# A change to a kernel

A Trainium2 kernel in raw Bass. Each change is traced through the code before it is run; then its result is given, and at the end why.

## The inputs

From the reference program:

~~~python
D_MODEL = 1024
BATCH = 1
SEQ = 1024
DEPTH = 2
GRID_W = 64
Q_BLOCK = 128
HEAD_DIM = 64
EPS = 1e-6
ROPE_THETA = 10000.0
A_HEADS = 8
A_KV_HEADS = 2
A_GROUPS = A_HEADS // A_KV_HEADS
A_Q = A_HEADS * HEAD_DIM
A_KV = A_KV_HEADS * HEAD_DIM
A_OUT = A_Q
B_HEADS = 8
B_NOPE = 64
B_ROPE = 32
B_V = 64
B_Q_LORA = 256
B_KV_LORA = 128
B_OUT = B_HEADS * B_V
C_HEADS = 16
C_KV_HEADS = 4
C_GROUPS = C_HEADS // C_KV_HEADS
C_Q = C_HEADS * HEAD_DIM
C_KV = C_KV_HEADS * HEAD_DIM
WINDOW = 128
EVEN_IN = A_Q + 2 * A_KV + A_OUT + B_Q_LORA + B_KV_LORA + B_ROPE + B_OUT
EVEN_MIX = A_OUT + B_OUT
ODD_IN = C_Q + 2 * C_KV + C_Q
ODD_MIX = C_Q
N_EVEN = (DEPTH + 1) // 2
N_ODD = DEPTH // 2
DEPTH_2 = 1
CHUNK = 64
D_MIX = D_MODEL
D_LRU = D_MIX // 2
LRU_BLOCKS = 8
LRU_BLOCK = D_LRU // LRU_BLOCKS
CONV_WIDTH = 4
LRU_C = 8.0
GLA_HEADS = 4
GLA_DV = (D_MIX - D_LRU) // GLA_HEADS
GLA_DK = GLA_DV // 2
GLA_K = GLA_HEADS * GLA_DK
GLA_V = GLA_HEADS * GLA_DV
GATE_RANK = 16
GATE_TAU = 16.0
def setup_inputs(seed=0):
    out = dict(first_inputs(seed))
    for name, value in second_inputs(seed + 1).items():
        if name != "x":
            out[name + "_2"] = value
    return out
def setup_inputs(seed=0):
    import zlib
    import numpy as np
    out = dict(_drawn_inputs(seed))
    spreads = {}
    factors = {'norm_w': 8.0,
     'a_q_norm': 8.0,
     'a_k_norm': 8.0,
     'b_q_lora_norm': 8.0,
     'b_kv_lora_norm': 8.0,
     'c_sink': 8.0,
     'norm1_2': 2.899,
     'lru_ba_2': 36.326,
     'lru_bi_2': 32.542,
     'gla_b_alpha_2': 8.0,
     'gla_norm_2': 6.818,
     'norm2_2': 4.29,
     'final_norm_2': 7.767,
     'conv_b_2': 3.217}
    for name, (base, spread) in spreads.items():
        noise = np.random.default_rng([zlib.crc32(name.encode()), seed]).standard_normal(out[name].shape)
        drawn = base * np.exp(spread * noise) if base else spread * noise
        out[name] = __import__('jax').numpy.asarray(drawn.astype(out[name].dtype))
    for name, factor in factors.items():
        out[name] = (out[name] * factor).astype(out[name].dtype)
    return out
~~~

## The kernel

This version passes the check below. Parts that the changes do not touch are left out, as marked.

~~~python
from contextlib import ExitStack
import numpy as np
import concourse.bass as bass
from concourse import mybir
F32 = mybir.dt.float32
F32R = mybir.dt.float32r
ALU = mybir.AluOpType
ACT = mybir.ActivationFunctionType
AX_X = mybir.AxisListType.X
P = 128
SEQ = 1024
DM = 1024
TT = SEQ // P
DT = DM // P
HALF = 512
HD = 64
EPS = 1e-6
GRID_W = 64
# ... lines 19 to 26 left out
D_FF = 2816
# ... lines 28 to 33 left out
def shape_constants():
# ... lines 35 to 51 left out
    row, col = tok // GRID_W, tok % GRID_W
# ... lines 53 to 55 left out
    at = angles(tok, B_ROPE)
# ... lines 57 to 65 left out
    at, where = 0, {}
# ... lines 67 to 70 left out
class Signal:
    def __init__(self, sem, known):
        self.sem, self.known, self.n, self.values = sem, known, 0, {}
    def up(self, *key, by=1):
        self.n += by
        self.values[key] = self.n
        return self.sem, by
    def landed(self, *key):
        return self.up(*key, by=16)
    def at(self, *key):
        return self.sem, (1 if self.known is None else self.known[key])
# ... lines 82 to 88 left out
    def up(self, *key):
        return self.chain.up(self.name, *key)
    def at(self, *key):
        return self.chain.at(self.name, *key)
def rows(i, n=P):
    return slice(i * n, (i + 1) * n)
def halves(h):
    return slice(h * HALF, (h + 1) * HALF)
def build(nc, d, where, known):
    pe, act, dve, pool, sp = nc.tensor, nc.scalar, nc.vector, nc.gpsimd, nc.sync
    ctx = ExitStack()
    signals = {}
    def signal(name):
        signals[name] = Signal(ctx.enter_context(nc.semaphore(name)), known[name] if known else None)
        return signals[name]
    BASE = 16512
    def place(name, kb, shape, dt=F32):
        return nc.alloc_sbuf_tensor_at(name, shape, dt, offset=BASE + int(kb * 1024))
# ... lines 107 to 109 left out
    ps = ctx.enter_context(nc.psum_tensor("ps", [P, 8, HALF], F32))
    def pair(b, r=slice(0, P)):
        return ps[r, b:b + 2, :].rearrange("p b n -> p (b n)")
# ... lines 113 to 118 left out
    MS, SR, RC, RC2 = (place(n, 1.125 + 0.03125 * i, [P, TT]) for i, n in enumerate(("MS", "SR", "RC", "RC2")))
# ... lines 120 to 123 left out
    NM, RS, RI, MX, ES = (place(n, 1.53125 + 0.03125 * i, [P, 4]) for i, n in enumerate(("NM", "RS", "RI", "MX", "ES")))
# ... lines 125 to 128 left out
    SM = place("SM", 2.5625, [P, 2, 3, TT])
    SLOPE = place("SLOPE", 2.75, [P, C_HEADS])
    SINK = place("SINK", 2.8125, [P, C_HEADS])
    NSINK = place("NSINK", 2.875, [P, C_HEADS])
    X = place("X", 3, [P, DT, SEQ])
    SQX = place("SQX", 35, [P, 3, SEQ])
    MIX = place("MIX", 79.5, [P, DT, SEQ])
    T1 = place("T1", 111.5, [P, 2, SEQ])
    WR = place("WR", 119.5, [P, 2, DT, P])
    WH = place("WH", 127.5, [P, 2, DT, P], F32R)
    WL = place("WL", 135.5, [P, 2, DT, P], F32R)
    HH = place("HH", 143.5, [P, DT, SEQ], F32R)
    HL = place("HL", 175.5, [P, DT, SEQ], F32R)
    class Stage:
# ... lines 143 to 150 stand in the diff
    tiles = []
    def tile(*args, **more):
        tiles.append(Tile(*args, **more))
        return len(tiles) - 1
    def cols(w, c0, m=P):
        v = w.rearrange("(k p) n -> p k n", p=P)
        return lambda dst: [(dst, v[:, :, c0:c0 + m])]
    w_loaded = [signal("w_loaded0"), signal("w_loaded1")]
    w_high, w_low, w_used = signal("w_high"), signal("w_low"), signal("w_used")
    ev_act, ev_dve = signal("ev_act"), signal("ev_dve")
    def evicted(t):
        return (ev_act if tiles[t].gone == "act" else ev_dve).at(t)
    def sp_weights(t):
        s, w = t % 2, tiles[t]
        if t >= 2:
            sp.wait_ge(*w_low.at(t - 2))
        for value in w.after() if w.after else ():
            sp.wait_ge(*value)
        for dst, src in w.pieces(WR[:, s, 0:w.kt, 0:w.m]):
            sp.dma_start(dst, src).then_inc(*w_loaded[s].landed(t))
    def act_high(t):
        s, w = t % 2, tiles[t]
        act.wait_ge(*w_loaded[s].at(t))
        if t >= 2:
            act.wait_ge(*w_used.at(t - 2))
        act.activation(WH[:, s, 0:w.kt, 0:w.m], WR[:, s, 0:w.kt, 0:w.m], ACT.Copy).then_inc(*w_high.up(t))
    def pool_low(t):
        s, w = t % 2, tiles[t]
        pool.wait_ge(*w_high.at(t))
        pool.tensor_tensor(WL[:, s, 0:w.kt, 0:w.m], WR[:, s, 0:w.kt, 0:w.m], WH[:, s, 0:w.kt, 0:w.m].bitcast(F32),
                           ALU.subtract).then_inc(*w_low.up(t))
    def pe_tile(t, high, low, made=None, beside=None):
        s, w = t % 2, tiles[t]
        pe.wait_ge(*w_low.at(t))
        if t >= 2:
            pe.wait_ge(*evicted(t - 2))
        for k in range(w.kt):
            if made:
                pe.wait_ge(*made(k))
            for n, (wt, x) in enumerate(((WH, high), (WH, low), (WL, high))):
                for h in range(2):
                    last = pe.matmul(ps[0:w.m, 2 * s + h, :], wt[:, s, k, 0:w.m], x[:, k, halves(h)],
                                     start=(k == 0 and n == 0), stop=(k == w.kt - 1 and n == 2))
            if k == w.kt - 1:
                last.then_inc(*w_used.up(t))
            if beside:
                beside(k)
    def act_evict(t, dst, func=ACT.Copy, scale=1.0):
        act.wait_ge(*w_used.at(t))
        act.activation(dst, pair(2 * (t % 2), slice(0, tiles[t].m)), func, scale=scale).then_inc(*ev_act.up(t))
    even_in, odd_in, second_in = d["even_w_in"][0], d["odd_w_in"][0], d["w_in_2"][0]
    EVEN_LAT = [tile(cols(even_in, E_CQ + i * P)) for i in range(3)]
    EVEN_V = tile(cols(even_in, E_V))
    EVEN_KR = tile(cols(even_in, E_KR, B_ROPE), m=B_ROPE)
    QK_ORDER = (4, 0, 1, 2, 3)
    EVEN_QK = [tile(cols(even_in, E_Q + i * P)) for i in QK_ORDER]
    EVEN_GATES = [tile(cols(even_in, c0 + i * P)) for i in range(4) for c0 in (E_GA, E_GB)]
    EVEN_PROJ = EVEN_LAT + [EVEN_V, EVEN_KR] + EVEN_QK + EVEN_GATES
    uq = d["b_w_uq"][0].rearrange("(k p) (h e) -> p k h e", p=P, e=B_NOPE + B_ROPE)
    def nope(i):
        def pieces(dst):
            v = dst.rearrange("p k (h e) -> p k h e", h=2)
            return [(v[:, k, :, :], uq[:, k, 2 * i:2 * i + 2, 0:B_NOPE]) for k in range(2)]
        return pieces
    def ropes(i):
        def pieces(dst):
            v = dst.rearrange("p k (h e) -> p k h e", h=4)
            return [(v[:, k, :, :], uq[:, k, 4 * i:4 * i + 4, B_NOPE:]) for k in range(2)]
        return pieces
    B_PARTS = [("n", 0), ("k", 0), ("r", 0), ("r", 1), ("n", 1), ("k", 1), ("n", 2), ("k", 2), ("n", 3), ("k", 3)]
    uk = d["b_w_uk"][0].rearrange("c h e -> c (h e)")
    B_PROJ = [tile(cols(uk, i * P), kt=1) if part == "k" else tile((nope if part == "n" else ropes)(i), kt=2)
              for part, i in B_PARTS]
    EVEN_OUT = [tile(cols(d["even_w_out"][0], i * P), gone="dve") for i in range(8)]
    ODD_GATES = [tile(cols(odd_in, O_G + i * P)) for i in range(8)]
    ODD_Q = [tile(cols(odd_in, O_Q + i * P)) for i in range(8)]
    ODD_KV = [tile(cols(odd_in, O_K + i * P)) for i in range(4)]
    ODD_OUT = [tile(cols(d["odd_w_out"][0], i * P), gone="dve") for i in range(8)]
    S_LRU = [tile(cols(second_in, S_LX + i * P)) for i in range(4)]
    S_Z16 = tile(cols(second_in, S_Z + 16 - P))
    S_KEY = [tile(cols(second_in, S_K + i * P)) for i in range(2)]
    S_VAL = [tile(cols(second_in, S_V + i * P)) for i in range(4)]
# ... lines 233 to 240 stand in the diff
        for i, t in enumerate(ts):
            if upto is None or t + 1 <= upto:
                act_high(t + 1)
            evict(i, t)
    sq_made, sq_summed = signal("sq_made"), signal("sq_summed")
    tok_summed, ms_made, sr_made, rc_made = signal("tok_summed"), signal("ms_made"), signal("sr_made"), signal("rc_made")
    spread_made, spread_turned = signal("spread_made"), signal("spread_turned")
    def act_square(n, f, buffer=None, gain=1.0, made=sq_made, summed=sq_summed, at=FIRST):
        buffer = buffer or at.sq
        if f >= 2:
            act.wait_ge(*summed.at(n, f - 2))
        act.activation(buffer[:, f % 2, :], at.x[:, f, :], ACT.Square, scale=gain).then_inc(*made.up(n, f))
    def dve_no_squares(n, buffer=SQX, summed=sq_summed):
        dve.memset(buffer[:, 2, :], 0.0).then_inc(*summed.up(n, -1))
    def dve_add_square(n, f, buffer=SQX, made=sq_made, summed=sq_summed):
        dve.wait_ge(*made.at(n, f))
        dve.wait_ge(*summed.at(n, f - 1))
        dve.tensor_tensor(buffer[:, 2, :], buffer[:, 2, :], buffer[:, f % 2, :], ALU.add).then_inc(*summed.up(n, f))
    def pe_token_sums(n, bank, buffer=SQX, summed=sq_summed):
        pe.wait_ge(*summed.at(n, DT - 1))
        for t in range(TT):
            last = pe.matmul(ps[:, bank, t:t + 1], buffer[:, 2, rows(t)], ONEC[:, 0:1], start=True, stop=True)
# ... lines 263 to 266 left out
    def dve_inverse_root(n, sums, out):
        dve.tensor_scalar(MS[:, :], sums, 1.0 / DM, EPS, ALU.mult, ALU.add).then_inc(*ms_made.up(n))
        dve.wait_ge(*sr_made.at(n))
        dve.reciprocal(out[:, :], SR[:, :]).then_inc(*rc_made.up(n))
    def dve_spread(n, rc, at=FIRST):
        dve.wait_ge(*rc_made.at(n))
        dve.tensor_copy(at.sq[:, 0, :].rearrange("p (t n) -> p t n", t=TT),
                        rc[:, :].unsqueeze(2).to_broadcast([P, TT, P])).then_inc(*spread_made.up(n))
    def pe_spread(n, at=FIRST):
        pe.wait_ge(*spread_made.at(n))
        for t in range(TT):
            last = pe.transpose(pair(6)[:, rows(t)], at.sq[:, 0, rows(t)], IDENT[:, :])
        last.then_inc(*spread_turned.up(n))
    n_scaled, n_high, n_low = signal("n_scaled"), signal("n_high"), signal("n_low")
    def dve_normalize(n, gain, shift, turned=None, at=FIRST):
        dve.wait_ge(*spread_turned.at(turned or n))
        for f in range(DT + 1):
            if f < DT:
                if f >= 2:
                    dve.wait_ge(*n_low.at(n, f - 2))
                dve.scalar_tensor_tensor(T1[:, f % 2, :], at.x[:, f, :], gain[:, f:f + 1], pair(6), ALU.mult,
                                         ALU.mult).then_inc(*n_scaled.up(n, f))
            if f:
                p = f - 1
                dve.wait_ge(*n_high.at(n, p))
                dve.scalar_tensor_tensor(at.low[:, p, :], T1[:, p % 2, :], shift[:, p:p + 1] if shift is not None else 0.0,
                                         at.high[:, p, :].bitcast(F32), ALU.add, ALU.subtract).then_inc(*n_low.up(n, p))
    def act_normalize(n, shift, at=FIRST):
        for f in range(DT):
            act.wait_ge(*n_scaled.at(n, f))
            act.activation(at.high[:, f, :], T1[:, f % 2, :], ACT.Identity,
                           bias=shift[:, f:f + 1] if shift is not None else 0.0).then_inc(*n_high.up(n, f))
    m_high, m_low = signal("m_high"), signal("m_low")
    def act_split_mix(n):
        for f in range(DT):
            act.activation(HH[:, f, :], MIX[:, f, :], ACT.Copy).then_inc(*m_high.up(n, f))
    def dve_split_mix(n):
        for f in range(DT):
            dve.wait_ge(*m_high.at(n, f))
            dve.tensor_tensor(HL[:, f, :], MIX[:, f, :], HH[:, f, :].bitcast(F32), ALU.subtract).then_inc(*m_low.up(n, f))
    def dve_residual(t, f, gate=None, at=FIRST):
        dve.wait_ge(*w_used.at(t))
        dve.scalar_tensor_tensor(at.x[:, f, :], pair(2 * (t % 2)), gate[:, f:f + 1] if gate is not None else 1.0, at.x[:, f, :],
                                 ALU.mult, ALU.add).then_inc(*ev_dve.up(t))
    def act_out_tiles(ts, n, more=None, at=FIRST):
        for f, t in enumerate(ts):
            if f + 1 < DT:
                act_high(t + 1)
            act.wait_ge(*ev_dve.at(t))
            act_square(n, f, at=at)
            if more:
                more(f)
# ... lines 319 to 330 left out
    col, packs = {}, []
    for pack, columns, of in ((PACKA, COLA, rows_a), (PACKB, COLB, rows_b)):
        r0 = 0
        for name, src, n in of:
# ... lines 335 to 341 left out
        col[name] = COLB[:, r0 + j:r0 + j + 1]
# ... lines 343 to 353 left out
    def sp_mod_rows(n):
# ... lines 355 to 357 left out
        sp.dma_start(MKW[:, n % 2, :], d["ada_w"][layer, rows(k), part * DM:(part + 1) * DM]).then_inc(*mk_loaded[n % 2].landed(n))
    def dve_mod_rows(n):
# ... lines 360 to 362 left out
        if k:
            dve.wait_ge(*mk_used.at(n - 1))
            dve.scalar_tensor_tensor(MKA[:, :], w, c, MKA[:, :], ALU.mult, ALU.add).then_inc(*mk_used.up(n))
# ... lines 366 to 376 left out
    def dve_mod_part(m):
# ... lines 378 to 380 left out
        dve.tensor_tensor(MOD[:, c], ps[:, 6, 0:DT], col["ada_b"][:, c], ALU.add).then_inc(*mod_made.up("part", m))
# ... lines 382 to 384 left out
    def dve_mod_gain(layer):
        dve.scalar_tensor_tensor(GS[:, layer, :], MOD[:, 24 * layer + 8:24 * layer + 16], 1.0,
                                 col["norm_w"][:, 8 * layer:8 * layer + 8], ALU.add, ALU.mult).then_inc(
            *mod_made.up(layer, "gain"))
        dve.wait_ge(*mod_made.at(layer, "gain"))
    def sp_start():
        sp.dma_start(IDENT[:, :], const("ident")).then_inc(*ident_in.landed())
# ... lines 392 to 395 left out
        for i, (dst, src) in enumerate(packs):
            sp.dma_start(dst, src).then_inc(*packs_in.landed(i))
        for k in range(DT):
            if k >= 4:
                sp.wait_ge(*awk_used.at(k - 4))
            sp.dma_start(AWK[:, k % 4, :], d["ada_w"][0, rows(k), 0:2 * DM]).then_inc(*awk_loaded[k % 4].landed(k))
# ... lines 402 to 422 left out
    def act_start():
        for t in range(TT):
# ... lines 425 to 428 left out
            if t == 2:
                act.wait_ge(*cols_copied.at())
                act.activation(CS[:, :], col["c"], ACT.Silu).then_inc(*cs_made.up())
        act_root(0)
        for f in range(DT):
            act.wait_ge(*x_turned.at(f))
            act.activation(X[:, f, :], pair(2 * (f % 2)), ACT.Copy).then_inc(*x_copied.up(f))
    def dve_start():
# ... lines 437 to 443 left out
        for k in range(DT):
# ... lines 445 to 450 left out
            elif k < DT - 1:
                dve.scalar_tensor_tensor(ACK[:, :], w, c, ACK[:, :], ALU.mult, ALU.add).then_inc(*awk_used.up(k))
            else:
                for half in range(2):
                    n = slice(half * DM, (half + 1) * DM)
                    dve.scalar_tensor_tensor(ACK[:, n], w[:, n], c, ACK[:, n], ALU.mult, ALU.add).then_inc(
                        *awk_used.up(k, half))
            if k == 1:
# ... lines 459 to 461 left out
                dve.wait_ge(*spread_turned.at(0))
# ... lines 463 to 466 left out
        dve.tensor_tensor(MOD[:, 0:16], ps[:, 4, 0:16], col["ada_b"][:, 0:16], ALU.add).then_inc(*mod_made.up(0, "sum", "first"))
        dve.wait_ge(*mod_made.at(0, "sum", "first"))
        dve_mod_gain(0)
    def dve_modulate():
        for f in range(DT + 1):
            if f < DT and f % 2:
                if f >= 2:
                    dve.wait_ge(*n_low.at(0, f - 2))
                dve.wait_ge(*xn_made.at(f))
                dve.tensor_scalar(T1[:, f % 2, :], XN[:, f, :], GS[:, 0, f:f + 1], MOD[:, f:f + 1], ALU.mult,
                                  ALU.add).then_inc(*n_scaled.up(0, f))
            if f:
                p = f - 1
                dve.wait_ge(*n_high.at(0, p))
                dve.tensor_tensor(HL[:, p, :], T1[:, p % 2, :], HH[:, p, :].bitcast(F32), ALU.subtract).then_inc(
                    *n_low.up(0, p))
    def act_modulate():
        act.wait_ge(*mod_made.at(0, "gain"))
        for f in range(DT):
            if f % 2 == 0:
                if f >= 2:
                    act.wait_ge(*n_low.at(0, f - 2))
# ... lines 489 to 493 left out
            act.activation(HH[:, f, :], T1[:, f % 2, :], ACT.Copy).then_inc(*n_high.up(0, f))
# ... lines 495 to 503 left out
    CQH, CQL = place("CQH", 35, [P, 2, SEQ], F32R), place("CQL", 15, [P, 2, SEQ], F32R)
    CKH, CKL = place("CKH", 23, [P, 1, SEQ], F32R), place("CKL", 27, [P, 1, SEQ], F32R)
# ... lines 506 to 520 left out
    def sp_even_proj():
# ... lines 522 to 525 left out
        sp.dma_start(d["spill"], X[:, :, :]).then_inc(*x_spilled.landed(0))
        for j, t in enumerate(EVEN_PROJ):
            if j + 2 < len(EVEN_PROJ):
                sp_weights(t + 2)
            if j == 0:
                sp.wait_ge(*ack_summed.at(1))
                sp.wait_ge(*n_low.at(0, DT - 1))
                for i, (dst, n) in enumerate(((COSA, "cosA"), (SINA, "sinA"), (SWAPA, "swapA"), (BLK, "blk64"), (COSB, "cosB"),
                                              (SINB, "sinB"), (SWAPB, "swapB"))):
                    sp.dma_start(dst[:, :], const(n)).then_inc(*tables_in.landed(i))
# ... lines 536 to 539 left out
    def act_rope_copy(t, r, gain, rows_=slice(0, P), square=True, G=None):
        g = (G if G is not None else RG0)[rows_, (r + 1) % 2, :]
        act.wait_ge(*w_used.at(t))
        if not square:
            act.activation(g, pair(2 * (t % 2), rows_), ACT.Copy, scale=gain).then_inc(*ev_act.up(t))
            return
        act.activation(g, pair(2 * (t % 2), rows_), ACT.Copy, scale=gain).then_inc(*rope_copied.up(r))
        act.activation(RSQ[rows_, r % 2, :], pair(2 * (t % 2), rows_), ACT.Square).then_inc(*ev_act.up(t))
# ... lines 548 to 573 left out
    def dve_rope_add(r, dst, cos, sin, rows_=slice(0, P)):
# ... lines 575 to 691 left out
        dve.tensor_tensor(S1[:, :], ps[:, 4, 0:TT], S1[:, :], ALU.add).then_inc(*lat_ms.up("both"))
# ... lines 693 to 782 left out
    QN, KN, QR = place("QN", 143.5, [P, 4, SEQ]), place("KN", 159.5, [P, 4, SEQ]), place("QR", 175.5, [P, 2, SEQ])
# ... lines 784 to 802 left out
    def act_query(D, h, piece):
# ... lines 804 to 810 left out
        else:
            src, at = QR[rows(h % 4, 32), h // 4, :], rope_parts_of(h)[piece - 3]
            act.activation(D.QRS[h % 2][at:at + 32, :], src, ACT.Copy).then_inc(*r_high.up(g, h, piece - 3))
    def rest_query(eng, D, h, piece):
# ... lines 815 to 824 left out
        else:
            src, parts = QR[rows(h % 4, 32), h // 4, :], rope_parts_of(h)
# ... lines 827 to 1042 left out
    def pe_b_proj():
        pe.wait_ge(*e_done.at("A", N - 1))
        pe.wait_ge(*uv_low.at())
        for i, t in enumerate(B_PROJ):
            high, low = (CKH, CKL) if B_PARTS[i][0] == "k" else (CQH, CQL)
# ... lines 1048 to 1087 left out
    def dve_b_proj():
        for piece in range(3):
            rest_query(dve, B, 0, piece)
        for r in range(2):
            g, dst = BG[:, (r + 1) % 2, :], QR[:, r, :]
# ... lines 1093 to 1219 left out
    C_PTH, C_PTL = place("C_PTH", 183.5, [P, 2, 3, 4, P], F32R), place("C_PTL", 195.5, [P, 2, 3, 4, P], F32R)
# ... lines 1221 to 1327 left out
    def dve_c_low(u):
        low, turned = of_pair(u, C_PTL)
        high, _ = of_pair(u, C_PTH)
# ... lines 1331 to 1345 left out
    def dve_c_add(g):
# ... lines 1347 to 1349 left out
        for e in range(2):
            high, low = (x.rearrange("p (t e n) -> p e t n", t=2, e=2)[:, e]
# ... lines 1352 to 1400 left out
    def act_c_high(u):
        high, turned = of_pair(u, C_PTH)
# ... lines 1403 to 1620 left out
    def pe_turn_values(f):
        pe.wait_ge(*ev_act.at(S_VAL[f]))
# ... lines 1623 to 1638 left out
    def pe_output(hd):
        f, hr = hd // 2, rows(hd % 2, HD)
        if hd < 2:
            pe.wait_ge(*state.at(NCH - 1, 1))
            pe.wait_ge(*ev_act.at(S_QRY[1]))
# ... lines 1644 to 1680 left out
    def act_recurrent(t):
# ... lines 1682 to 1684 left out
        act.activation(RG[:, :], pair(4), ACT.Sigmoid, bias=col["lru_ba"][:, t:t + 1]).then_inc(*lru_r.up(t))
        if t:
            act.wait_ge(*lru_h.at(t - 1))
        act.activation(IG[:, :], pair(6), ACT.Sigmoid, bias=col["lru_bi"][:, t:t + 1]).then_inc(*lru_i.up(t))
# ... lines 1689 to 1696 left out
    def act_log_gates():
        for f in range(2):
            act.wait_ge(*gla_mm.at(f))
            act.activation(LA[f][:, :], pair(4 + 2 * f), ACT.Identity, bias=col["b_alpha"][:, f:f + 1]).then_inc(*gla_z.up(f))
# ... lines 1701 to 1712 left out
    def act_values(f):
        act.wait_ge(*v_turned.at(f))
        act.activation(VT[:, :, rows(f)], pair(4 + 2 * (f % 2)).rearrange("p (t n) -> p t n", t=TT),
                       ACT.Copy).then_inc(*v_copied.up(f))
# ... lines 1717 to 1724 left out
    def act_mix_high(f):
        act.wait_ge(*gate_mixed.at(f))
        act.activation(HM[:, f, :], MIX[:, f, :], ACT.Copy).then_inc(*m_high.up(2, f))
# ... lines 1728 to 1784 left out
    def dve_conv(t):
        w = col["conv_w"]
        dve.wait_ge(*ev_act.at(S_LRU[t]))
        if t:
            dve.wait_ge(*lru_ix.at(t - 1))
        dve.tensor_scalar(CV[:, :], LX[:, t % 2, 3:SEQ + 3], w[:, 12 + t:13 + t], col["conv_b"][:, t:t + 1], ALU.mult,
                          ALU.add).then_inc(*lru_conv.up(t, 3))
        for j in range(2, -1, -1):
            dve.wait_ge(*lru_conv.at(t, j + 1))
            dve.scalar_tensor_tensor(CV[:, :], LX[:, t % 2, j:SEQ + j], w[:, 4 * j + t:4 * j + t + 1], CV[:, :], ALU.mult,
                                     ALU.add).then_inc(*lru_conv.up(t, j))
    def dve_recurrent(t):
# ... lines 1797 to 1801 left out
        dve.scalar_tensor_tensor(E2[:, :], E2[:, :], 1.0, RG[:, :], ALU.add, ALU.mult).then_inc(*lru_sq.up(t))
    def dve_scan(t):
# ... lines 1804 to 1806 left out
        dve.tensor_tensor_scan(MIX[:, t, :], AG[:, :], IG[:, :], 0.0, ALU.mult, ALU.add).then_inc(*lru_h.up(t))
    def dve_decay(f):
        dve.wait_ge(*gla_ln.at(f))
        dve.scalar_tensor_tensor(LA[f][:, :], LA[f][:, :], 0.0, T3[f][:, :], ALU.min, ALU.subtract).then_inc(*gla_lg.up(f))
# ... lines 1811 to 1813 left out
        dve.tensor_tensor_scan(BC[:, :], INS[:, :], LA[f][:, :], 0.0, ALU.mult, ALU.add).then_inc(*gla_bc.up(f))
        chunks = BC[:, :].rearrange("p (c t) -> p c t", t=CHUNK)
        dve.wait_ge(*gla_bc.at(f))
        dve.tensor_tensor(T3[f][:, :].rearrange("p (c t) -> p c t", t=CHUNK),
                          chunks[:, :, CHUNK - 1:CHUNK].to_broadcast([P, NCH, CHUNK]), chunks,
                          ALU.subtract).then_inc(*gla_left.up(f))
    def dve_keys(f):
        dve.wait_ge(*ev_act.at(S_KEY[f]))
# ... lines 1822 to 1826 left out
    def dve_state(c):
        for f in range(2):
# ... lines 1829 to 1831 left out
            for h in range(2):
                hr, bank = rows(h, HD), 4 + 2 * (c % 2) + f
# ... lines 1834 to 1839 left out
    def dve_output_move(hd):
        dve.wait_ge(*o_sq.at(hd))
        dve.tensor_scalar(MIX[:, 4 + hd, :], pair(4 + 2 * (hd % 2)), col["gla_norm"], None, ALU.mult).then_inc(*o_moved.up(hd))
    def dve_output_norm(hd):
        small = SM[:, hd % 2, :, :]
        dve.wait_ge(*o_sums.at(hd))
        dve.tensor_scalar(small[:, 0, :], ps[:, 4 + 2 * (hd % 2), 0:TT], 1.0 / P, EPS, ALU.mult, ALU.add).then_inc(*o_ms.up(hd))
# ... lines 1847 to 1854 left out
    def dve_mix(f):
        dve.wait_ge(*ev_act.at(S_GATES[f]))
# ... lines 1857 to 1862 left out
        dve.tensor_tensor(LM[:, f, :], MIX[:, f, :], HM[:, f, :].bitcast(F32), ALU.subtract).then_inc(*m_low.up(2, f))
# ... lines 1864 to 1869 left out
        dve_normalize(2, GAINS, None, turned="gained")
# ... lines 1871 to 1903 left out
                dve_mix(j - 14)
        dve_mix(7)
    def sp_second_out():
        sp_weights(S_OUT[0])
        sp_weights(S_OUT[1])
        sp.wait_ge(*w_used.at(S_PROJ[-1]))
        sp.dma_start(LAST.x[:, 0:2, :], d["spill"][:, 0:2, :]).then_inc(*x_first.landed())
        sp.dma_start(LAST.x[:, 2:DT, :], d["spill"][:, 2:DT, :]).then_inc(*x_back.landed(2))
        for t in S_OUT[2:]:
            sp_weights(t)
    def pe_second_out():
        for f, t in enumerate(S_OUT):
            pe_tile(t, HM, LM, made=(lambda k: m_low.at(2, k)) if f == 0 else None)
# ... lines 1917 to 1927 stand in the diff
            if f == 0:
                dve.wait_ge(*x_first.at())
            elif f == 2:
                dve.wait_ge(*x_back.at(2))
            dve_residual(t, f, at=LAST)
            dve_add_square(3, f, LAST.sq)
# ... lines 1934 to 2038 stand in the diff
    PAIRS = (0, 2, 6, 4)
    def out_scaled(t):
        return (out_act if t % 2 else out_dve).at(t)
    def sp_end():
        out_rows = d["out"][0].rearrange("(t p) n -> t p n", p=P)
        for t in range(TT):
            sp.wait_ge(*out_scaled(t))
            sp.dma_start(out_rows[t], OUT[:, t, :]).then_inc(*stored.landed(t))
        sp.wait_ge(*stored.at(TT - 1))
    def pe_end_turn(t, f):
        pe.wait_ge(*x_gained.at(f))
        return pe.transpose(pair(PAIRS[t % 4])[:, rows(f)], XG[:, f, rows(t)], IDENT[:, :])
    def pe_end():
        for t in range(2):
            pe_end_turn(t, DT - 1).then_inc(*out_turned.up(t))
# ... lines 2054 to 2060 stand in the diff
                pe.wait_ge(*out_scaled(t - 4))
            for f in range(DT):
                last = pe_end_turn(t, f)
# ... lines 2064 to 2070 stand in the diff
        act.wait_ge(*rc_made.at(4))
        for t in range(1, TT, 2):
            act.wait_ge(*out_turned.at(t))
            act.activation(OUT[:, t, :], pair(PAIRS[t % 4]), ACT.Copy, scale=RC[:, t:t + 1]).then_inc(*out_act.up(t))
    def dve_end():
        dve_add_square(4, DT - 1, LAST.sq)
        dve.wait_ge(*tok_summed.at(4))
        dve_inverse_root(4, ps[:, 4, 0:TT], RC)
        dve.wait_ge(*rc_made.at(4))
        for t in range(0, TT, 2):
            dve.wait_ge(*out_turned.at(t))
            dve.tensor_scalar(OUT[:, t, :], pair(PAIRS[t % 4]), RC[:, t:t + 1], None, ALU.mult).then_inc(*out_dve.up(t))
    def sync_engine():
        sp_start()
# ... lines 2085 to 2176 left out
~~~

## The check

Each version is built for the chip and then run in the instruction-level simulator with its race detector on. The run must end, and the outputs must be finite and agree with the reference within bounds. A version can fail by a data race, a semaphore race, a deadlock, NaN or inf, wrong values, a read of memory that it has not written, or a refusal by the build. The simulator fills memory that was never written with NaN and refuses most reads of bytes that still belong to an earlier tile.

## Change 1, to the kernel above

~~~diff
--- before.py
+++ after.py
@@ -143,8 +143,7 @@
         def __init__(self, x, squares, high, low):
             self.x, self.sq, self.high, self.low = x, squares, high, low
     FIRST = Stage(X, SQX, HH, HL)
-    LAST = Stage(place("XF", 143.5, [P, DT, SEQ]), place("SQF", 67.25, [P, 3, SEQ]), place("HHF", 79.5, [P, DT, SEQ], F32R),
-                 place("HLF", 175.5, [P, DT, SEQ], F32R))
+    LAST = Stage(place("XF", 143.5, [P, DT, SEQ]), place("SQF", 67.25, [P, 3, SEQ]), None, None)
     class Tile:
         def __init__(self, pieces, kt=DT, m=P, gone="act", after=None):
             self.pieces, self.kt, self.m, self.gone, self.after = pieces, kt, m, gone, after
@@ -233,8 +232,6 @@
     S_QRY = [tile(cols(second_in, S_Q + i * P)) for i in range(2)]
     S_GATES = [tile(cols(second_in, c0 + i * P)) for c0 in (S_LG, S_G) for i in range(4)]
     S_OUT = [tile(cols(d["w_out_2"][0], i * P), gone="dve") for i in range(8)]
-    FFN = [tile(cols(d["w_ffn_in_2"][0], g * D_FF + i * 2 * P + v * P), gone=("act", "dve")[g])
-           for i in range(D_FF // (2 * P)) for v in range(2) for g in range(2)]
     def act_tiles(ts, evict, first=False, upto=None):
         if first:
             act_high(ts[0])
@@ -1917,11 +1914,16 @@
         pe_token_sums(3, 4, LAST.sq)
         pe_spread(3, LAST)
     def act_second_out():
-        act_out_tiles(S_OUT, 3, at=LAST)
+        def more(f):
+            if f == 6:
+                for o in range(RING):
+                    act_weight_high(0, o)
+        act_out_tiles(S_OUT, 3, more, at=LAST)
         act_root(3)
     def pool_second_out():
         for t in S_OUT:
             pool_low(t)
+        pool_first_weights()
     def dve_second_out():
         dve_no_squares(3, LAST.sq)
         for f, t in enumerate(S_OUT):
@@ -1934,105 +1936,319 @@
         dve.wait_ge(*tok_summed.at(3))
         dve_inverse_root(3, ps[:, 4, 0:TT], RC)
         dve_spread(3, RC, LAST)
-    ROUNDS = D_FF // (2 * P)
-    OW = place("OW", 3, [P, 2, DM])
-    OWH, OWL = place("OWH", 11, [P, 2, DM], F32R), place("OWL", 19, [P, 2, DM], F32R)
-    SG, AT = place("SG", 27, [P, 2, SEQ]), place("AT", 35, [P, 2, SEQ])
-    AH, AL = place("AH", 43, [P, 2, SEQ], F32R), place("AL", 51, [P, 2, SEQ], F32R)
+    NPAIR, NPROD, RING, HK = D_FF // P, 7, 6, DT // 2
+    M5, M3, M4, M2, M1, M7, M6 = range(NPROD)
+    BANK = (0, 1, 2, 3, 0, 1, 2)
+    WS = place("WS", 119.5, [P, DT, 2, P])
+    WSH, WSL = place("WSH", 83, [P, RING, HK, P], F32R), place("WSL", 95, [P, RING, HK, P], F32R)
+    WSR = place("WSR", 95, [P, RING, HK, P])
+    B_AT = (175.5, 191.5, 3, 19, 35, 51, 67)
+    BH = [place(f"BH{o}", kb, [P, HK, HALF], F32R) for o, kb in enumerate(B_AT)]
+    BL = [place(f"BL{o}", kb + 8, [P, HK, HALF], F32R) for o, kb in enumerate(B_AT)]
+    BR = [place(f"BR{o}", kb + 8, [P, HK, HALF]) for o, kb in enumerate(B_AT)]
+    RAW = {(k, n): place(f"RAW{k}{n}", B_AT[M7 if k else M6] + 8 * (1 - n), [P, HK, HALF])
+           for k in range(2) for n in range(2)}
+    CG, CU = place("CG", 107, [P, SEQ]), place("CU", 111, [P, SEQ])
+    OW = place("OW", 131.5, [P, DM])
+    A_OW = [[place(f"{n}{i}", kb, [P, SEQ], F32R) for n, kb in zip(("AH", "AL", "OWH", "OWL"), kbs)]
+            for i, kbs in enumerate(((115, 127.5, 135.5, 139.5), (175.5, 179.5, 183.5, 187.5)))]
+    ws_loaded, ws_sum, ws_high, ws_low, ws_used = (signal("ws_loaded"), signal("ws_sum"), signal("ws_high"), signal("ws_low"),
+                                                   signal("ws_used"))
+    b_raw, b_sum, b_high, b_low = signal("b_raw"), signal("b_sum"), signal("b_high"), signal("b_low")
+    m_copied, m_added, silu_made, product_made = (signal("m_copied"), signal("m_added"), signal("silu_made"),
+                                                  signal("product_made"))
     ow_loaded, ow_high, ow_low = signal("ow_loaded"), signal("ow_high"), signal("ow_low")
     a_high, a_low, y_done, y_added = signal("a_high"), signal("a_low"), signal("y_done"), signal("y_added")
+    LAST_Y, N1, N2 = NPAIR - 2, halves(0), halves(1)
+    def buffers(j):
+        return A_OW[1 if j == NPAIR - 1 else 0]
+    def w_block(g, k):
+        return WS[:, HK * k:HK * (k + 1), g, :]
+    W_SUMS = {M5: ((0, 0), (0, 1), ALU.add), M2: ((1, 0), (1, 1), ALU.add), M1: ((0, 0), (1, 1), ALU.add),
+              M7: ((0, 1), (1, 1), ALU.subtract), M6: ((1, 0), (0, 0), ALU.subtract)}
+    W_PLAIN = {M3: (0, 0), M4: (1, 1)}
+    H_SUMS = {M3: ((0, 1), (1, 1), ALU.subtract), M4: ((1, 0), (0, 0), ALU.subtract), M1: ((0, 0), (1, 1), ALU.add),
+              M7: ((1, 0), (1, 1), ALU.add), M6: ((0, 0), (0, 1), ALU.add)}
+    H_PLAIN = {M5: (1, 1), M2: (0, 0)}
+    def chunks_of(o):
+        return [slice(k, k + 1) for k in range(HK)] if o in (M5, M3) else [slice(0, 2), slice(2, 4)]
+    def sp_pair(j):
+        if j:
+            sp.wait_ge(*ws_sum.at(NPROD * (j - 1) + M6))
+        else:
+            sp.wait_ge(*w_low.at(S_OUT[-1]))
+        w = d["w_ffn_in_2"][0].rearrange("(k p) n -> p k n", p=P)
+        for g in range(2):
+            sp.dma_start(WS[:, :, g, :], w[:, :, g * D_FF + j * P:g * D_FF + (j + 1) * P]).then_inc(*ws_loaded.landed(j, g))
     def sp_ffn():
-        sp_weights(FFN[0])
-        sp.wait_ge(*w_used.at(S_OUT[-1]))
-        for i in range(ROUNDS):
-            if i:
-                sp.wait_ge(*ow_low.at(i - 1))
-            sp.dma_start(OW[:, :, :], d["w_ffn_out_2"][0].rearrange("(c k p) n -> c p k n", p=P, k=2)[i]).then_inc(
-                *ow_loaded.landed(i))
-            for j in range(4):
-                if 4 * i + j + 1 < len(FFN):
-                    sp_weights(FFN[4 * i + j + 1])
+        sp_pair(0)
+        for j in range(NPAIR):
+            if j:
+                sp_pair(j)
+                sp.wait_ge(*ow_low.at(j - 1))
+            else:
+                sp.wait_ge(*w_used.at(S_OUT[-1]))
+            sp.dma_start(OW[:, :], d["w_ffn_out_2"][0][rows(j), :]).then_inc(*ow_loaded.landed(j))
+    def pool_weight_sum(j, o):
+        q = NPROD * j + o
+        a, b, op = W_SUMS[o]
+        pool.wait_ge(*ws_loaded.at(j, 1))
+        if q >= RING:
+            pool.wait_ge(*ws_used.at(q - RING))
+        pool.tensor_tensor(WSR[:, q % RING, :, :], w_block(*a), w_block(*b), op).then_inc(*ws_sum.up(q))
+    def act_weight_high(j, o):
+        q = NPROD * j + o
+        if o in W_SUMS:
+            act.wait_ge(*ws_sum.at(q))
+            src = WSR[:, q % RING, :, :]
+        else:
+            act.wait_ge(*ws_loaded.at(j, 1))
+            if q >= RING:
+                act.wait_ge(*ws_used.at(q - RING))
+            src = w_block(*W_PLAIN[o])
+        act.activation(WSH[:, q % RING, :, :], src, ACT.Copy).then_inc(*ws_high.up(q))
+    def pool_weight_low(j, o):
+        q = NPROD * j + o
+        src = WSR[:, q % RING, :, :] if o in W_SUMS else w_block(*W_PLAIN[o])
+        pool.wait_ge(*ws_high.at(q))
+        pool.tensor_tensor(WSL[:, q % RING, :, :], src, WSH[:, q % RING, :, :].bitcast(F32), ALU.subtract).then_inc(*ws_low.up(q))
+    def dve_block(k, n):
+        for i in range(HK):
+            f = HK * k + i
+            dve.scalar_tensor_tensor(RAW[k, n][:, i, :], LAST.x[:, f, halves(n)], col["norm2"][:, f:f + 1],
+                                     ps[:, 6 + n, :], ALU.mult, ALU.mult).then_inc(*b_raw.up(k, n, i))
+    def pool_operand_sum(o):
+        a, b, op = H_SUMS[o]
+        for i, c in enumerate(chunks_of(o)):
+            for block in (a, b):
+                pool.wait_ge(*b_raw.at(*block, c.stop - 1))
+            if o in (M7, M6):
+                pool.wait_ge(*(b_low.at(M5, HK - 1) if o == M7 else b_low.at(M2, 1)))
+            pool.tensor_tensor(BR[o][:, c, :], RAW[a][:, c, :], RAW[b][:, c, :],
+                               op).then_inc(*b_sum.up(o, i))
+    def act_operand_high(o):
+        for i, c in enumerate(chunks_of(o)):
+            if o in H_SUMS:
+                act.wait_ge(*b_sum.at(o, i))
+                src = BR[o][:, c, :]
+            else:
+                act.wait_ge(*b_raw.at(*H_PLAIN[o], c.stop - 1))
+                src = RAW[H_PLAIN[o]][:, c, :]
+            act.activation(BH[o][:, c, :], src, ACT.Copy).then_inc(*b_high.up(o, i))
+    def dve_operand_low(o):
+        for i, c in enumerate(chunks_of(o)):
+            src = (BR[o] if o in H_SUMS else RAW[H_PLAIN[o]])[:, c, :]
+            dve.wait_ge(*b_high.at(o, i))
+            dve.tensor_tensor(BL[o][:, c, :], src, BH[o][:, c, :].bitcast(F32), ALU.subtract).then_inc(*b_low.up(o, i))
+    def pe_product(j, o):
+        q = NPROD * j + o
+        pe.wait_ge(*ws_low.at(q))
+        if o == M1:
+            pe.wait_ge(*m_copied.at(j, M5, 1))
+        elif o == M7:
+            pe.wait_ge(*m_copied.at(j, M3, 0))
+            pe.wait_ge(*m_added.at(j, "3+5"))
+        elif o == M6:
+            pe.wait_ge(*m_copied.at(j, M4, 0))
+            pe.wait_ge(*m_added.at(j, "4-5"))
+        elif j:
+            pe.wait_ge(*m_added.at(j - 1, {M5: "1-2+3", M3: "gate", M4: "value", M2: "3-2"}[o]))
+        for k in range(HK):
+            if j == 0:
+                for i, c in enumerate(chunks_of(o)):
+                    if c.start == k:
+                        pe.wait_ge(*b_low.at(o, i))
+            for n, (w, x) in enumerate(((WSH, BH), (WSH, BL), (WSL, BH))):
+                last = pe.matmul(ps[:, BANK[o], :], w[:, q % RING, k, :], x[o][:, k, :], start=(k == 0 and n == 0),
+                                 stop=(k == HK - 1 and n == 2))
+        last.then_inc(*ws_used.up(q))
+    def pe_ffn_out(j, n, first=True, last=True):
+        ah, al, owh, owl = buffers(j)
+        if n == 0:
+            pe.wait_ge(*ow_low.at(j))
+            pe.wait_ge(*a_high.at(j, 1))
+        for m, (w, x) in enumerate(((owh, ah), (owl, ah), (owh, al))):
+            if n == 0 and m == 2:
+                pe.wait_ge(*a_low.at(j, 1))
+            for h in range(2):
+                done = pe.matmul(ps[:, 4 + 2 * (n % 2) + h, :], w[:, rows(n)], x[:, halves(h)], start=(first and m == 0),
+                                 stop=(last and m == 2))
+        return done
+    def pe_y_free(r, n):
+        if n >= 2:
+            pe.wait_ge(*y_added.at(r, n - 2))
+        elif r:
+            pe.wait_ge(*y_added.at(r - 1, n + DT - 2))
+    def pe_y(r, n):
+        pe_y_free(r, n)
+        pe_ffn_out(r, n).then_inc(*y_done.up(r, n))
     def pe_ffn():
-        for i in range(ROUNDS):
-            for j in range(4):
-                t = FFN[4 * i + j]
-                pe_tile(t, LAST.high, LAST.low, made=(lambda k: n_low.at(3, k)) if t == FFN[0] else None)
-            pe.wait_ge(*ow_low.at(i))
-            pe.wait_ge(*a_low.at(i, 0))
-            if i:
-                pe.wait_ge(*y_added.at(i - 1, DT - 1))
-            pe_ffn_out(i, 0, 0)
-            pe_ffn_out(i, 1, 0)
-            for n in range(DT):
-                if n >= 2:
-                    pe.wait_ge(*y_added.at(i, n - 2))
-                    pe_ffn_out(i, n, 0)
-                pe_ffn_out(i, n, 1).then_inc(*y_done.up(i, n))
-                if i == ROUNDS - 1 and n >= 2:
-                    for t in range(2):
-                        pe_end_turn(t, n - 2)
+        for j in range(NPAIR):
+            for o in range(NPROD):
+                pe_product(j, o)
+                if 1 <= j <= LAST_Y and M3 <= o <= M1:
+                    pe_y(j - 1, 2 * (o - M3))
+                    pe_y(j - 1, 2 * (o - M3) + 1)
+        r = LAST_Y
+        for n in range(2):
+            pe_y_free(r, n)
+            pe_ffn_out(r, n, last=False)
+        for n in range(DT):
+            if n >= 2:
+                pe_y_free(r, n)
+                pe_ffn_out(r, n, last=False)
+            pe_ffn_out(r + 1, n, first=False).then_inc(*y_done.up(r, n))
+            if n >= 2:
+                for t in range(2):
+                    pe_end_turn(t, n - 2)
         for t in range(2):
             pe_end_turn(t, DT - 2)
-    def pe_ffn_out(i, n, k):
-        for m, (w, x) in enumerate(((OWH, AH), (OWL, AH), (OWH, AL))):
-            if n == 0 and k == 1 and m == 0:
-                pe.wait_ge(*a_high.at(i, 1))
-            if n == 0 and k == 1 and m == 2:
-                pe.wait_ge(*a_low.at(i, 1))
+    def act_a_high(j, h):
+        act.wait_ge(*product_made.at(j, h))
+        if 1 <= j < NPAIR - 1:
+            act.wait_ge(*y_done.at(j - 1, DT - 1))
+        act.activation(buffers(j)[0][:, halves(h)], CU[:, halves(h)], ACT.Copy).then_inc(*a_high.up(j, h))
+    def act_copy_products(j, o):
+        act.wait_ge(*ws_used.at(NPROD * j + o))
+        for i, dst in enumerate({M5: (CG[:, N1], CG[:, N2]), M3: (CU[:, N2],), M4: (CU[:, N1],)}[o]):
+            if j:
+                act.wait_ge(*(product_made.at(j - 1, 1) if o == M5 else a_low.at(j - 1, 1)))
+            act.activation(dst, ps[:, BANK[o], :], ACT.Copy).then_inc(*m_copied.up(j, o, i))
+    def act_out_high(j):
+        act.wait_ge(*ow_loaded.at(j))
+        if j == NPAIR - 1:
+            act.wait_ge(*ws_used.at(NPROD * j + M5))
+        elif j:
+            act.wait_ge(*y_done.at(j - 1, DT - 1))
+        act.activation(buffers(j)[2][:, :], OW[:, :], ACT.Copy).then_inc(*ow_high.up(j))
+    def act_ffn():
+        for o in range(NPROD):
+            act_operand_high(o)
+            if o in (M4, M2, M1):
+                act_copy_products(0, o - M4)
+            if o == M1:
+                act_weight_high(0, M6)
+        for j in range(NPAIR):
+            more = j + 1 < NPAIR
+            if j:
+                act_weight_high(j, M6)
+                act_copy_products(j, M5)
+                act_copy_products(j, M3)
+            if more:
+                act_weight_high(j + 1, M5)
+            if j:
+                act_copy_products(j, M4)
+            if more:
+                for o in (M3, M4, M2):
+                    act_weight_high(j + 1, o)
+            act_out_high(j)
+            act.wait_ge(*m_added.at(j, "gate"))
+            act.activation(CG[:, :], CG[:, :], ACT.Silu).then_inc(*silu_made.up(j))
+            if more:
+                act_weight_high(j + 1, M1)
+            act_a_high(j, 0)
+            act_a_high(j, 1)
+            if more:
+                act_weight_high(j + 1, M7)
+    def pool_out_low(j):
+        pool.wait_ge(*ow_high.at(j))
+        pool.tensor_tensor(buffers(j)[3][:, :], OW[:, :], buffers(j)[2][:, :].bitcast(F32), ALU.subtract).then_inc(*ow_low.up(j))
+    def pool_first_weights():
+        for o in (M5, M2, M1, M7):
+            pool_weight_sum(0, o)
+        for o in range(RING):
+            pool_weight_low(0, o)
+    def pool_ffn():
+        for o in (M3, M4, M1, M7):
+            pool_operand_sum(o)
+            if o == M1:
+                pool_weight_sum(0, M6)
+        pool_operand_sum(M6)
+        pool_weight_low(0, M6)
+        for j in range(NPAIR):
+            more = j + 1 < NPAIR
+            if j:
+                pool_weight_sum(j, M6)
+                pool_weight_low(j, M6)
+            for o in (M5, M3, M4, M2):
+                if more:
+                    if o in W_SUMS:
+                        pool_weight_sum(j + 1, o)
+                    pool_weight_low(j + 1, o)
+            pool_out_low(j)
+            for o in (M1, M7):
+                if more:
+                    pool_weight_sum(j + 1, o)
+                    pool_weight_low(j + 1, o)
+    def dve_add(j, name, after, dst, a, b, op=ALU.add, copied=None, waits=()):
+        dve.wait_ge(*ws_used.at(NPROD * j + after))
+        if copied:
+            dve.wait_ge(*m_copied.at(j, *copied))
+        for key in waits:
+            dve.wait_ge(*m_added.at(j, key))
+        dve.tensor_tensor(dst, a, b, op).then_inc(*m_added.up(j, name))
+    def dve_after(j, o):
+        bank = [ps[:, b, :] for b in range(4)]
+        if o == M3:
+            dve_add(j, "3+5", M3, CG[:, N2], CG[:, N2], bank[BANK[M3]], copied=(M3, 0))
+        elif o == M4:
+            dve_add(j, "4-5", M4, CG[:, N1], bank[BANK[M4]], CG[:, N1], ALU.subtract, copied=(M4, 0))
+        elif o == M2:
+            dve_add(j, "2+4", M2, CU[:, N1], CU[:, N1], bank[BANK[M2]])
+            dve_add(j, "3-2", M2, CU[:, N2], CU[:, N2], bank[BANK[M2]], ALU.subtract)
+        elif o == M1:
+            dve_add(j, "1+4-5", M1, CG[:, N1], CG[:, N1], bank[BANK[M1]], waits=("4-5",))
+            dve_add(j, "1-2+3", M1, CU[:, N2], CU[:, N2], bank[BANK[M1]], waits=("3-2",))
+        elif o == M7:
+            dve_add(j, "gate", M7, CG[:, N1], CG[:, N1], bank[BANK[M7]], waits=("1+4-5",))
+            dve_product(j, 0)
+        elif o == M6:
+            dve_add(j, "value", M6, CU[:, N2], CU[:, N2], bank[BANK[M6]], waits=("1-2+3",))
+            dve_product(j, 1)
             for h in range(2):
-                last = pe.matmul(ps[:, 4 + 2 * (n % 2) + h, :], w[:, k, rows(n)], x[:, k, halves(h)],
-                                 start=(k == 0 and m == 0), stop=(k == 1 and m == 2))
-        return last
-    def act_ffn():
-        act_high(FFN[0])
-        act_normalize(3, None, LAST)
-        for i in range(ROUNDS):
-            for j in range(4):
-                v, g = divmod(j, 2)
-                t = FFN[4 * i + j]
-                if t + 1 <= FFN[-1]:
-                    act_high(t + 1)
-                if g == 0:
-                    act.wait_ge(*w_used.at(t))
-                    act.activation(SG[:, v, :], pair(2 * (t % 2)), ACT.Silu).then_inc(*ev_act.up(t))
-                    if v == 0:
-                        act.wait_ge(*ow_loaded.at(i))
-                        if i:
-                            act.wait_ge(*y_done.at(i - 1, DT - 1))
-                        act.activation(OWH[:, :, :], OW[:, :, :], ACT.Copy).then_inc(*ow_high.up(i))
-                else:
-                    act.wait_ge(*ev_dve.at(t))
-                    act.activation(AH[:, v, :], AT[:, v, :], ACT.Copy).then_inc(*a_high.up(i, v))
-    def pool_ffn():
-        pool_low(FFN[0])
-        for i in range(ROUNDS):
-            for j in range(4):
-                if 4 * i + j + 1 < len(FFN):
-                    pool_low(FFN[4 * i + j + 1])
-                if j == 0:
-                    pool.wait_ge(*ow_high.at(i))
-                    pool.tensor_tensor(OWL[:, :, :], OW[:, :, :], OWH[:, :, :].bitcast(F32),
-                                       ALU.subtract).then_inc(*ow_low.up(i))
+                dve.wait_ge(*a_high.at(j, h))
+                dve.tensor_tensor(buffers(j)[1][:, halves(h)], CU[:, halves(h)], buffers(j)[0][:, halves(h)].bitcast(F32),
+                                  ALU.subtract).then_inc(*a_low.up(j, h))
+    def dve_product(j, h):
+        dve.wait_ge(*silu_made.at(j))
+        dve.wait_ge(*m_added.at(j, ("2+4", "value")[h]))
+        dve.tensor_tensor(CU[:, halves(h)], CU[:, halves(h)], CG[:, halves(h)], ALU.mult).then_inc(*product_made.up(j, h))
+    def dve_y(r, n):
+        dve.wait_ge(*y_done.at(r, n))
+        dve.tensor_tensor(LAST.x[:, n, :], pair(4 + 2 * (n % 2)), LAST.x[:, n, :], ALU.add).then_inc(*y_added.up(r, n))
     def dve_ffn():
-        dve_normalize(3, col["norm2"], None, at=LAST)
-        for i in range(ROUNDS):
-            for v in range(2):
-                t = FFN[4 * i + 2 * v + 1]
-                dve.wait_ge(*w_used.at(t))
-                dve.wait_ge(*ev_act.at(t - 1))
-                dve.tensor_tensor(AT[:, v, :], SG[:, v, :], pair(2 * (t % 2)), ALU.mult).then_inc(*ev_dve.up(t))
-                dve.wait_ge(*a_high.at(i, v))
-                dve.tensor_tensor(AL[:, v, :], AT[:, v, :], AH[:, v, :].bitcast(F32), ALU.subtract).then_inc(*a_low.up(i, v))
-            for n in range(DT):
-                dve.wait_ge(*y_done.at(i, n))
-                dve.tensor_tensor(LAST.x[:, n, :], pair(4 + 2 * (n % 2)), LAST.x[:, n, :], ALU.add).then_inc(*y_added.up(i, n))
-                if i == ROUNDS - 1:
-                    if n == 0:
-                        dve_no_squares(4, LAST.sq)
-                    else:
-                        dve_add_square(4, n - 1, LAST.sq)
+        dve.wait_ge(*spread_turned.at(3))
+        dve_block(1, 1)
+        dve_operand_low(M5)
+        dve_block(0, 1)
+        dve_operand_low(M3)
+        dve_block(1, 0)
+        dve_block(0, 0)
+        dve_operand_low(M4)
+        dve_operand_low(M2)
+        dve_after(0, M3)
+        dve_after(0, M4)
+        dve_operand_low(M1)
+        dve_after(0, M2)
+        dve_operand_low(M7)
+        dve_after(0, M1)
+        dve_operand_low(M6)
+        dve_after(0, M7)
+        dve_after(0, M6)
+        for j in range(1, NPAIR):
+            for o in range(M3, NPROD):
+                dve_after(j, o)
+                if j <= LAST_Y and o <= M1:
+                    dve_y(j - 1, 2 * (o - M3))
+                    dve_y(j - 1, 2 * (o - M3) + 1)
+        for n in range(DT):
+            dve_y(LAST_Y, n)
+            if n == 0:
+                dve_no_squares(4, LAST.sq)
+            else:
+                dve_add_square(4, n - 1, LAST.sq)
     OUT = place("OUT", 3, [P, TT, DM])
-    XG = place("XG", 79.5, [P, DT, SEQ])
+    XG = place("XG", 35, [P, DT, SEQ])
     stored, out_turned = signal("stored"), signal("out_turned")
     x_gained, out_act = signal("end_act").steps("gained", "out")
     out_dve = signal("out_dve")
@@ -2054,7 +2270,7 @@
         pe_token_sums(4, 4, LAST.sq)
         for t in range(2, TT):
             if t == 2:
-                pe.wait_ge(*y_added.at(ROUNDS - 1, DT - 1))
+                pe.wait_ge(*y_added.at(LAST_Y, DT - 1))
             elif t == 3:
                 pe.wait_ge(*ms_made.at(4))
             else:
@@ -2064,7 +2280,7 @@
             last.then_inc(*out_turned.up(t))
     def act_end():
         for f in range(DT):
-            act.wait_ge(*y_added.at(ROUNDS - 1, f))
+            act.wait_ge(*y_added.at(LAST_Y, f))
             act_square(4, f, at=LAST)
             act.activation(XG[:, f, :], LAST.x[:, f, :], ACT.Copy, scale=col["final2"][:, f:f + 1]).then_inc(*x_gained.up(f))
         act_root(4)
~~~

### Trace

1. Hunks in order.
 - LAST keeps XF (143.5–175.5 KB) and SQF (67.25–79.25). HHF and HLF go, as do the FFN tiles.
 - act_second_out gains six act_weight_high calls at f==6. pool_second_out gains pool_first_weights.
 - The FFN becomes 22 pairs of seven products on banks 0–3, with output on banks 4–7. It adds ring WSH 83–95, WSL/WSR 95–107, CG 107–111, CU 111–115, WS 119.5–127.5, OW 131.5–135.5, A_OW sets, BH/BL/BR/RAW, and their semaphores.
 - XG moves to 35–67. The end waits name LAST_Y=20.

2. Space. Each BH is 4·512·4 = 8 KB, and the highest end is 191.5+16 = 207.5 KB. In bytes, 16512+212480 = 228992, under 224 KiB = 229376. WS is 8·2·128·4 = 8 KB, exactly the old WR. It fits.

3. Algebra. With A[g,k] and B[k,n], the tables give M1=(A00+A11)(B00+B11), M2=(A10+A11)B00, M3=A00(B01−B11), M4=A11(B10−B00), M5=(A00+A01)B11, M6=(A10−A00)(B00+B01) and M7=(A01−A11)(B10+B11).
 - CG[N1] = M4−M5+M1+M7 and CG[N2] = M5+M3.
 - CU[N1] = M4+M2 and CU[N2] = M3−M2+M1+M6. All four match the Strassen sums.
 - g=0 goes through Silu as before. Each operand is still split high/low with three matmuls.

4. Early weights. Does the f==6 block lock? act_high(S_OUT[7]) precedes `more`, so pool_low(S_OUT[7]) can finish. SP passes `w_low.at(S_OUT[-1])`, and ws_loaded reaches 32. Pool then sums q=0,3,4,5, and ACT makes q=0..5 without needing f=7. No cycle arises.
 - These writes fall on MIX bytes (79.5–111.5). ACT has already waited for ev_dve(S_OUT[6]), behind dve_mix(7) on DVE. WSR sums follow w_high(S_OUT[7]), which follows ev_dve(S_OUT[5]).
 - The placements of HM and LM are left out, so their distance from 83–107 is not visible. No printed line shows a clash.

5. WS reload. sp_pair(j) waits for ws_sum(7(j−1)+6). Plain M3/M4 blocks are read by ACT and then by pool_weight_low, which waits for ws_high. Both lows precede the M6 sum in pool's stream. The M6 sum reads WS last, so the reload is ordered. Two DMAs share ws_loaded, but every wait asks for the full 32(j+1), and the next pair starts only after those waits have passed.

6. RAW aliases: (1,1)=51–59=BH[M7]; (1,0)=59–67=BR[M7]; (0,1)=67–75=BH[M6]; (0,0)=75–83=BR[M6].
 - Sum M7 writes RAW(1,0) in place, its own first input. BH[M7] overwrites RAW(1,1) after b_sum(M7,i); readers M3 and M1 are earlier on pool, and M5's DVE reader is covered by `b_low.at(M5, HK - 1)`.
 - Sum M6 overwrites RAW(0,0) after `b_low.at(M2, 1)`. That wait also covers M4, an earlier pool reader.
 - RAW(0,1) covers the SQF spread buffer; dve_ffn first waits for spread_turned(3), after the transposes reading it.

7. Ring. q=6 uses slot 0. The pool sum waits for ws_used(0), ACT waits for that sum, and the low waits for ws_high. Plain q=8 waits for ws_used(2) in ACT. Middle q=7j+10 (M2 of j+1) waits for product M1(j). PE reads are therefore finished before WSH or WSL changes.

8. Product banks are 0,1,2,3,0,1,2.
 - M1 takes bank 0 after both M5 copies. M7 waits for copied M3 and "3+5". M6 waits for copied M4 and "4-5".
 - The next M5, M3, M4 and M2 wait for "1-2+3", "gate", "value" and "3-2", the last reader of each bank.
 - ACT and DVE both read bank 1, but DVE waits for m_copied(M3,0); bank 2 is handled likewise. Those waits exclude collisions.

9. Same-engine read-after-write on DVE. "1+4-5" waits for "4-5"; "1-2+3" for "3-2"; "gate" for "1+4-5"; "value" for "1-2+3"; products for "2+4" or "value". The Trainium skill's VectorE page says DRAIN is no visibility fence, so these waits matter. dve_y(r,n) reads an earlier dve_y result: PE waits for y_added(r,n−2), or (r−1,n+6) for n<2, before y_done. That carries the order.

10. First pair, possible cycle: dve_after(0,M4) needs ACT's M4 copy, which follows act_operand_high(M1). That needs pool's M1 sum, which needs only b_raw. All four blocks are done. Pool M6 needs ws_used(0) and b_low(M2,1), both earlier. silu(0) needs ACT highs q=7..10, hence products up to M1, then gate from M7. Operand low M6 is queued before that gate, so the chain advances.

11. Middle j=10. ACT high M6 needs product M5; copies M5 and M3 release "3+5" and y 0,1; copy M4 releases y 2,3. Highs q=7j+8 and 7j+9 need products M4 and M2; high M2 of j+1 needs M1. act_out_high needs y_done(9,7), after M1 and y_added(9,5), which DVE gives after M2. Silu follows M7. product_made(j,1) does not wait for a_high(j,0), so ACT and DVE do not hold each other. Pool reaches pool_out_low after q=7j+10, whose sum needed ws_used(7j+4) and ws_loaded(j+1,1). No cycle.

12. Single buffers. Copy M5 waits for product_made(j−1,1); copies M3/M4 wait for a_low(j−1,1). a_high and ow_high wait for y_done(j−1,7), protecting AH, AL, OWH and OWL. OW reload waits for ow_low(j−1).

13. Last pair. j=21 uses 175.5–191.5 over BH/BL[M5] after ws_used(147). Y of 20 and 21 accumulate with start only in the first part, n=0 on banks 4,5 and n=1 on 6,7, and y_done(20,n) comes once per n. End transposes into banks 0–3 follow a_low(21,1). XG and SQF writes follow y_added(20,0) or y_done(20,0), after every product. Bank 6 waits for y_added(20,7).

14. Operands: pool touches SBUF only, each matmul fills one bank, and f32r tiles are written as F32R. DVE block has one PSUM input.

15. Weighing: no fault found. The riskiest access is BH/BR of M7 and M6 over RAW, where the b_low waits cover the DVE readers; the unseen HM/LM placement leaves residual doubt. The forecast is that the version passes.

Verdict before the run: it passes the check (chance of passing: 84 in 100).

### Result

The version passed the check. It also gave the right result on a Trainium2 chip.

## Why change 1 passed

A near version was refused by the build:

~~~text
AssertionError: tensor_tensor: in0 and in1 cannot both be in PSUM; an instruction reads at most one non-scalar input from PSUM (copy one to SBUF first)
  line 2326, in vector_engine: dve_ffn()
  line 2204, in dve_ffn: dve_after(0, M3)
  line 2168, in dve_after: dve_add(j, "3+5", M3, CG[:, N2], bank[BANK[M3]], bank[BANK[M5]])
  line 2163, in dve_add: dve.tensor_tensor(dst, a, b, op).then_inc(*m_added.up(j, name))
~~~

From that version to this one (the hunks that bear on the fault; 6 others are left out):

~~~diff
--- before.py
+++ after.py
@@ -1953,8 +1956,9 @@
                                                    signal("ws_used"))
     b_raw, b_sum, b_high, b_low = signal("b_raw"), signal("b_sum"), signal("b_high"), signal("b_low")
-    m_added, silu_made, product_made = signal("m_added"), signal("silu_made"), signal("product_made")
+    m_copied, m_added, silu_made, product_made = (signal("m_copied"), signal("m_added"), signal("silu_made"),
+                                                  signal("product_made"))
     ow_loaded, ow_high, ow_low = signal("ow_loaded"), signal("ow_high"), signal("ow_low")
     a_high, a_low, y_done, y_added = signal("a_high"), signal("a_low"), signal("y_done"), signal("y_added")
-    LAST_Y = NPAIR - 2
+    LAST_Y, N1, N2 = NPAIR - 2, halves(0), halves(1)
     def buffers(j):
         return A_OW[1 if j == NPAIR - 1 else 0]
@@ -2040,6 +2044,12 @@
         q = NPROD * j + o
         pe.wait_ge(*ws_low.at(q))
-        if o in (M1, M7, M6):
-            pe.wait_ge(*m_added.at(j, {M1: "4-5", M7: "3-2", M6: "2+4"}[o]))
+        if o == M1:
+            pe.wait_ge(*m_copied.at(j, M5, 1))
+        elif o == M7:
+            pe.wait_ge(*m_copied.at(j, M3, 0))
+            pe.wait_ge(*m_added.at(j, "3+5"))
+        elif o == M6:
+            pe.wait_ge(*m_copied.at(j, M4, 0))
+            pe.wait_ge(*m_added.at(j, "4-5"))
         elif j:
             pe.wait_ge(*m_added.at(j - 1, {M5: "1-2+3", M3: "gate", M4: "value", M2: "3-2"}[o]))
@@ -2099,4 +2109,10 @@
             act.wait_ge(*y_done.at(j - 1, DT - 1))
         act.activation(buffers(j)[0][:, halves(h)], CU[:, halves(h)], ACT.Copy).then_inc(*a_high.up(j, h))
+    def act_copy_products(j, o):
+        act.wait_ge(*ws_used.at(NPROD * j + o))
+        for i, dst in enumerate({M5: (CG[:, N1], CG[:, N2]), M3: (CU[:, N2],), M4: (CU[:, N1],)}[o]):
+            if j:
+                act.wait_ge(*(product_made.at(j - 1, 1) if o == M5 else a_low.at(j - 1, 1)))
+            act.activation(dst, ps[:, BANK[o], :], ACT.Copy).then_inc(*m_copied.up(j, o, i))
     def act_out_high(j):
         act.wait_ge(*ow_loaded.at(j))
@@ -2109,4 +2125,6 @@
         for o in range(NPROD):
             act_operand_high(o)
+            if o in (M4, M2, M1):
+                act_copy_products(0, o - M4)
             if o == M1:
                 act_weight_high(0, M6)
@@ -2115,16 +2133,22 @@
             if j:
                 act_weight_high(j, M6)
-            for o in (M5, M3, M4, M2):
-                if more:
+                act_copy_products(j, M5)
+                act_copy_products(j, M3)
+            if more:
+                act_weight_high(j + 1, M5)
+            if j:
+                act_copy_products(j, M4)
+            if more:
+                for o in (M3, M4, M2):
                     act_weight_high(j + 1, o)
             act_out_high(j)
+            act.wait_ge(*m_added.at(j, "gate"))
+            act.activation(CG[:, :], CG[:, :], ACT.Silu).then_inc(*silu_made.up(j))
             if more:
                 act_weight_high(j + 1, M1)
-            act.wait_ge(*m_added.at(j, "gate"))
-            act.activation(CG[:, :], CG[:, :], ACT.Silu).then_inc(*silu_made.up(j))
             act_a_high(j, 0)
+            act_a_high(j, 1)
             if more:
                 act_weight_high(j + 1, M7)
-            act_a_high(j, 1)
     def pool_out_low(j):
         pool.wait_ge(*ow_high.at(j))
@@ -2157,19 +2181,20 @@
                     pool_weight_sum(j + 1, o)
                     pool_weight_low(j + 1, o)
-    def dve_add(j, name, after, dst, a, b, op=ALU.add, waits=()):
+    def dve_add(j, name, after, dst, a, b, op=ALU.add, copied=None, waits=()):
         dve.wait_ge(*ws_used.at(NPROD * j + after))
+        if copied:
+            dve.wait_ge(*m_copied.at(j, *copied))
         for key in waits:
             dve.wait_ge(*m_added.at(j, key))
         dve.tensor_tensor(dst, a, b, op).then_inc(*m_added.up(j, name))
-    N1, N2 = halves(0), halves(1)
     def dve_after(j, o):
         bank = [ps[:, b, :] for b in range(4)]
         if o == M3:
-            dve_add(j, "3+5", M3, CG[:, N2], bank[BANK[M3]], bank[BANK[M5]])
+            dve_add(j, "3+5", M3, CG[:, N2], CG[:, N2], bank[BANK[M3]], copied=(M3, 0))
         elif o == M4:
-            dve_add(j, "4-5", M4, CG[:, N1], bank[BANK[M4]], bank[BANK[M5]], ALU.subtract)
+            dve_add(j, "4-5", M4, CG[:, N1], bank[BANK[M4]], CG[:, N1], ALU.subtract, copied=(M4, 0))
         elif o == M2:
-            dve_add(j, "2+4", M2, CU[:, N1], bank[BANK[M2]], bank[BANK[M4]])
-            dve_add(j, "3-2", M2, CU[:, N2], bank[BANK[M3]], bank[BANK[M2]], ALU.subtract)
+            dve_add(j, "2+4", M2, CU[:, N1], CU[:, N1], bank[BANK[M2]])
+            dve_add(j, "3-2", M2, CU[:, N2], CU[:, N2], bank[BANK[M2]], ALU.subtract)
         elif o == M1:
             dve_add(j, "1+4-5", M1, CG[:, N1], CG[:, N1], bank[BANK[M1]], waits=("4-5",))
~~~

The most exposed spot is combining seven products that arrive in PSUM. The deciding rule comes from the message and from the Trainium skill's PSUM page: a VectorE instruction takes at most one tensor input from PSUM. The page adds that with two, the chip reads the second as zeros and reports nothing.

The near version called `dve_add(j, "3+5", M3, CG[:, N2], bank[BANK[M3]], bank[BANK[M5]])`, with banks 1 and 0 both as inputs, and the build refused it. Its "4-5", "2+4" and "3-2" had the same form. Here `act_copy_products` first puts M5 into both halves of CG, M3 into `CU[:, N2]` and M4 into `CU[:, N1]`. Each of the four adds then takes one SBUF input and one bank.

The copies need their own order. `copied=(M3, 0)` and `copied=(M4, 0)` hold DVE until the data is in SBUF. Those counts also cover the earlier M5 copies, since ACT makes them first on one semaphore. `pe_product` waits for the copies before M1, M7 and M6 reuse banks 0, 1 and 2; M7 also waits for "3+5" and M6 for "4-5". For j > 0 the copies wait for `product_made` or `a_low` of pair j-1 before overwriting CG and CU.

The trace in hindsight. The forecast was right. Step 8 comes nearest to the repaired part, by naming the waits that guard banks 0 to 2 between ACT copies, DVE adds and the next products; steps 9 to 12 closed the dependencies and cycles. Step 14 is thin: it checks one PSUM input only for the DVE block, though the rule bites in the adds of `dve_after`, and it never says why the product copies exist. Step 4 left the placement of HM and LM open because those lines are left out; the simulator pass and the right result on the chip show no harm from it in those runs, but do not show where they lie.

To carry over. When a change combines several matmul results on VectorE, check each combining instruction for at most one tensor input from PSUM. Where a copy to SBUF supplies the other input, check the wait that orders the copy before the add, and the wait that holds the bank until both have read it.
